# A change to a kernel

A Trainium2 kernel in raw Bass. Each change is traced through the code before it is run; then its result is given, and at the end why.

## The inputs

From the reference program:

~~~python
D_MODEL = 1024
BATCH = 1
SEQ = 256
DEPTH = 1
CONV_WIDTH = 512
CONV_KERNEL = 31
N_HEADS = 8
QK_NOPE_DIM = 64
QK_ROPE_DIM = 32
V_HEAD_DIM = 64
Q_LORA_RANK = 384
KV_LORA_RANK = 256
ROPE_THETA = 10000.0
Q_BLOCK = 128
QK_HEAD_DIM = QK_NOPE_DIM + QK_ROPE_DIM
MLA_WIDTH = N_HEADS * V_HEAD_DIM
D_FF = 2816
FFN_KERNEL = 3
N_BRANCHES = 2
NORM_EPS = 1e-6
IN_SPLITS = (2 * CONV_WIDTH, Q_LORA_RANK, KV_LORA_RANK, QK_ROPE_DIM, N_BRANCHES * D_MODEL)
D_IN = 2 * CONV_WIDTH + Q_LORA_RANK + KV_LORA_RANK + QK_ROPE_DIM + N_BRANCHES * D_MODEL
DEPTH_2 = 2
CHUNK = 64
RMS_EPS = 1e-6
POOL_WINDOWS = (2, 4, 8, 16)
N_POOL_GROUPS = len(POOL_WINDOWS)
POOL_WIDTH = D_MODEL // 2
POOL_GROUP = POOL_WIDTH // N_POOL_GROUPS
CONV_CH = D_MODEL // 2
CONV_K = 3
MIX_IN0 = POOL_WIDTH + 3 * CONV_CH
HEAD_DIM = 64
N_Q_HEADS = D_MODEL // HEAD_DIM
N_KV_HEADS = 2
Q_PER_KV = N_Q_HEADS // N_KV_HEADS
WINDOW = 128
WINDOW_CHUNKS = -(-WINDOW // CHUNK)
N_BUCKETS = 32
MAX_DISTANCE = 128
def setup_inputs(seed=0):
    out = dict(first_inputs(seed))
    for name, value in second_inputs(seed + 1).items():
        if name != "x":
            out[name + "_2"] = value
    return out
def setup_inputs(seed=0):
    import zlib
    import numpy as np
    out = dict(_drawn_inputs(seed))
    spreads = {}
    factors = {'conv_ln_b': 2.702,
     'q_norm_g': 8.0,
     'kv_norm_g': 3.246,
     'ev_norm_ffn_2': 3.09,
     'od_norm_mix_2': 3.952,
     'od_sinks_2': 64.0,
     'od_b_o_2': 10.242,
     'od_norm_ffn_2': 2.67,
     'final_norm_2': 23.222,
     'od_b_qkv_2': 3.76}
    for name, (base, spread) in spreads.items():
        noise = np.random.default_rng([zlib.crc32(name.encode()), seed]).standard_normal(out[name].shape)
        drawn = base * np.exp(spread * noise) if base else spread * noise
        out[name] = __import__('jax').numpy.asarray(drawn.astype(out[name].dtype))
    for name, factor in factors.items():
        out[name] = (out[name] * factor).astype(out[name].dtype)
    return out
~~~

## The kernel

This version passes the check below. Parts that the changes do not touch are left out, as marked.

~~~python
import concourse.bass as bass
from concourse import mybir
from contextlib import ExitStack
import numpy as np
P = 128
T = 256
D = 1024
KD = D // P
CW = 512
TAPS = 31
PADC = TAPS // 2
QR, KVR = 384, 256
# ... lines 13 to 16 left out
NE = 8
FE = 3584
FC = FE // 512
DW = D + 2
# ... lines 21 to 32 left out
        self.at = {}
# ... lines 34 to 48 left out
def spread(first, count, before=0, after=0):
    return [-1] * before + list(range(first, first + count)) + [-1] * after
def make_plan():
    p = Plan()
    at = p.at
# ... lines 54 to 80 left out
    at["v1"] = len(p.jobs)
# ... lines 82 to 103 left out
        at[name] = len(p.jobs)
# ... lines 105 to 143 left out
AT = PLAN.at
# ... lines 145 to 147 left out
WHOLE = [0, 1] + list(range(PLAN.jobs[AT["v1"]][0][0], PLAN.jobs[AT["mla_out"]][0][0]))
# ... lines 149 to 215 left out
def program(nc, wall, x_d, params_d, consts_d, pos_d, onehot_d, relb_d, poolw_d, recip_d, fgain_d,
            mgain_d, scratch, rows_in, rows_out, out_d):
# ... lines 218 to 221 left out
    with ctx:
        top = [(nc.sbuf_base + 63) // 64 * 64]
        def place(name, shape, dt, at=None):
            size = (int(np.prod(shape[1:])) * 4 + 63) // 64 * 64
            off = top[0] if at is None else region + at
            if at is None:
                top[0] += size
            assert at is None or at + size <= region_size, name
            return nc.alloc_sbuf_tensor_at(name, shape, dt, offset=off)
        def sem(name):
            return ctx.enter_context(nc.semaphore(name))
        wraw = place("wraw", [P, NW, GW], f32)
        whi = place("whi", [P, NS, GW], f32r)
        wlo = place("wlo", [P, NS, GW], f32r)
        st = place("st", [P, 2, 16], f32)
        rgain = place("rgain", [P, KD, NE], f32)
        flag = place("flag", [P, 1], i32)
        ah = place("ah", [P, KD, T], f32r)
        al = place("al", [P, KD, T], f32r)
        xres = place("xres", [P, KD, T], f32)
        sq_at = top[0]
        sq = place("sq", [P, KD, T], f32)
        v1 = nc.alloc_sbuf_tensor_at("v1", [P, 2, 512], f32, offset=sq_at)
        rstd = place("rstd", [P, T], f32)
        rlat = place("rlat", [P, T], f32)
        rsq = place("rsq", [P, T], f32)
        ssum = place("ssum", [P, T], f32)
        var = place("var", [P, T], f32)
        par = place("par", [P, NPARAM], f32)
        con = place("con", [P, NCONST], f32)
        ones = place("ones", [P, P], f32)
        gfg = place("gfg", [P, KD], f32)
        nsk = place("nsk", [P, NH2], f32)
        rtm = place("rtm", [P, 2], f32)
        region = top[0]
        region_size = nc.sbuf_usable_end - 64 - region
        KB = 1024
        gates = place("gates", [P, 16, T], f32, 0)
        gsig = gates[:, 12:16, :]
        xg1 = place("xg1", [P, KD, T], f32, 16 * KB)
        lnh = place("lnh", [P, 4, T], f32r, 16 * KB)
        lnl = place("lnl", [P, 4, T], f32r, 20 * KB)
        UP = T + 2 * PADC
        u = place("u", [P, 4, UP], f32, 24 * KB)
        acc = place("acc", [P, 4, T], f32, 28 * KB + 512)
        tq = place("tq", [P, T], f32, 32 * KB + 512)
        cosb = place("cosb", [P, T], f32, 33 * KB + 512)
        sinb = place("sinb", [P, T], f32, 34 * KB + 512)
        kr = place("kr", [P, T], f32, 35 * KB + 512)
        lat = place("lat", [P, 5, T], f32, 36 * KB + 512)
        qhd = place("qhd", [P, 3, T], f32, 51 * KB + 512)
        khd = place("khd", [P, 3, T], f32, 54 * KB + 512)
        prob = place("prob", [P, 2, 2, T], f32, 46 * KB + 512)
        probT = place("probT", [P, 2, 2, T], f32, 57 * KB + 512)
        oh = place("oh", [P, 4, T], f32r, 61 * KB + 512)
        ol = place("ol", [P, 4, T], f32r, 65 * KB + 512)
        posi = place("posi", [P, T], i32, 57 * KB + 512)
        ang = place("ang", [P, 3, T], f32, 58 * KB + 512)
        ropet = place("ropet", [P, 2, T], f32, 61 * KB + 512)
        mh = place("mh", [P, KD, T], f32r, 24 * KB)
        ml = place("ml", [P, KD, T], f32r, 32 * KB)
        fh = place("fh", [P, NF, T], f32r, 24 * KB)
        fl = place("fl", [P, NF, T], f32r, 46 * KB)
        fpad = place("fpad", [P, 2, 2, T + 2], f32, 0)
        facc = place("facc", [P, 2, 2, T], f32, 4 * KB + 128)
        fact = place("fact", [P, 2, T], f32, 8 * KB + 128)
        fprod = place("fprod", [P, 2, T], f32, 10 * KB + 128)
        fside = place("fside", [P, 2, 2, T], f32, 16 * KB)
        fup = place("fup", [P, 2, T], f32, 4 * KB + 128)
        sq2 = place("sq2", [P, 2, T], f32, 8 * KB + 128)
        recip = place("recip", [P, 4, T], f32, 16 * KB)
        poolw = place("poolw", [P, 4, P], f32, 20 * KB)
        onehot = place("onehot", [32, 384], f32, 12 * KB + 256)
        relb = place("relb", [32, NH2], f32, 13 * KB + 768)
        ttab = place("ttab", [NH2, 384], f32, 14 * KB)
        pre = place("pre", [P, 2, T], f32, 0)
        z = place("z", [P, 4, T + 2], f32, 2 * KB)
        zc = place("zc", [P, 4, T], f32, 6 * KB + 128)
        PP = 16 + T
        pu = place("pu", [P, 4, PP], f32, 40 * KB)
        pa = place("pa", [P, PP], f32, 44 * KB + 512)
        pb_ = place("pb", [P, PP], f32, 45 * KB + 768)
        pooled = place("pooled", [P, 4, T], f32, 47 * KB)
        yb = place("yb", [P, 2, T], f32, 51 * KB)
        KX = 384
        oh2 = place("oh2", [P, KD, T], f32r, 0)
        ol2 = place("ol2", [P, KD, T], f32r, 8 * KB)
        btab = place("btab", [P, NH2, KX], f32, 24 * KB)
        q2 = place("q2", [P, KD, T], f32, 48 * KB)
        k2 = place("k2", [P, 2, T], f32, 56 * KB)
        v2 = place("v2", [P, 2, P], f32, 60 * KB)
# ... lines 313 to 319 stand in the diff
        atl = place("atl", [P, 2, 4, P], f32r, 12 * KB + 64)
        htm = place("htm", [P, 2, D], f32, 16 * KB + 64)
        xtm = place("xtm", [P, 2, D], f32, 24 * KB + 128)
        mgain = place("mgain", [P, D + P], f32, 64 * KB + 128)
        hrow = place("hrow", [P, 2, DW], f32, 56 * KB)
        fgain = place("fgain", [P, D], f32, 36 * KB)
        sg = place("sg", [P, 2, 512], f32, 40 * KB)
        act_ = place("act_", [P, 512], f32, 44 * KB)
        lg = place("lg", [P, 2, NE], f32, 46 * KB)
        rank = place("rank", [P, 2, NE], f32, 46 * KB + 64)
        ex = place("ex", [P, 2, NE], f32, 46 * KB + 128)
        rs = place("rs", [P, 16], f32, 46 * KB + 192)
        selm = place("selm", [P, 2, NE], f32, 46 * KB + 256)
        comb = place("comb", [P, 2, NE], f32, 46 * KB + 320)
        row = place("row", [P, 2, NE], f32, 46 * KB + 384)
        spill = place("spill", [P, 2, NE], f32, 46 * KB + 448)
        rr = place("rr", [P, 2, 2], f32, 46 * KB + 512)
        rsum = place("rsum", [P, 2], f32, 46 * KB + 576)
        idx = place("idx", [P, 4], i32, 46 * KB + 640)
        wrow = place("wrow", [P, 4], f32, 46 * KB + 704)
        cnt = place("cnt", [P, NE], f32, 46 * KB + 768)
        tabled = place("tabled", [P, 1], f32, 46 * KB + 832)
        table_ahead = place("table_ahead", [P, 1], f32, 46 * KB + 896)
        sel0 = place("sel0", [P, 2, P], f32, 32 * KB + 256)
        last = place("last", [P, 2, P], f32r, 33 * KB + 256)
        slot = place("slot", [P, 2], f32, 34 * KB + 256)
        cmp1 = place("cmp1", [P, 2, NE, NE], f32, 47 * KB)
        cmp2 = place("cmp2", [P, 2, NE, NE], f32, 47 * KB + 512)
        xgt = place("xgt", [P, D], f32, 48 * KB)
        ysb = place("ysb", [P, D], f32, 52 * KB)
        yrow1 = place("yrow1", [P, 2, D], f32, 56 * KB)
        yrow2 = place("yrow2", [P, 2, D], f32, 16 * KB + 64)
        outb = place("outb", [P, 2, D], f32, 0)
        ylh = place("ylh", [P, D], f32r, 48 * KB)
        yll = place("yll", [P, D], f32r, 8 * KB)
        junk = place("junk", [P, D], f32, 40 * KB)
        psum = ctx.enter_context(nc.psum_tensor("psum", [P, 8, 512], f32))
        bank = [psum[:, i, :] for i in range(8)]
        ident = con[:, CC["ident"]:CC["ident"] + P]
        before = con[:, CC["before"]:CC["before"] + P]
        first_row = con[:, CC["first_row"]:CC["first_row"] + 2 * NE]
        rows0 = mgain[:, D:D + P]
        def pcol(name, i):
            return par[:, COL[name] + i:COL[name] + i + 1]
        w_loaded = [sem(f"w_loaded{i}") for i in range(NW)]
        hi_done, lo_done = sem("hi_done"), sem("lo_done")
        jobs_done = sem("jobs_done")
        granules_used = sem("granules_used")
        drained = [sem(f"drained{i}") for i in range(4)]
        x_loaded, par_loaded, con_loaded = sem("x_loaded"), sem("par_loaded"), sem("con_loaded")
        ones_set = sem("ones_set")
        gain_loaded, first_loaded = sem("gain_loaded"), sem("first_loaded")
        late = sem("late_loaded")
        sq_done, stat_done, stat_read = sem("sq_done"), sem("stat_done"), sem("stat_read")
        var_done, std_done = sem("var_done"), sem("std_done")
        summed, pool_step = sem("summed"), sem("pool_step")
        sq2_done, summed2 = sem("sq2_done"), sem("summed2")
        var2_done, rsq_done, rstd_sqrt = sem("var2_done"), sem("rsq_done"), sem("rstd_sqrt")
        norm_done, values_turned = sem("norm_done"), sem("values_turned")
        table_loaded, f_side, f_pool = sem("table_loaded"), sem("f_side"), sem("f_pool")
        h_hi, h_lo = sem("h_hi"), sem("h_lo")
        xg1_done = sem("xg1_done")
        lat_normed = sem("lat_normed")
        ln_silu, ln_hi, ln_lo = sem("ln_silu"), sem("ln_hi"), sem("ln_lo")
        o_hi, o_lo = sem("o_hi"), sem("o_lo")
        m_sum, m_hi, m_lo = sem("m_sum"), sem("m_hi"), sem("m_lo")
        f_hi, f_lo = sem("f_hi"), sem("f_lo")
        f_act, f_prod, f_tap, f_acc = sem("f_act"), sem("f_prod"), sem("f_tap"), sem("f_acc")
        vstep, astep = sem("vstep"), sem("astep")
        gate_sig, glu_done, gates_sig = sem("gate_sig"), sem("glu_done"), sem("gates_sig")
        conv_step, xc_done, xn_done = sem("conv_step"), sem("xc_done"), sem("xn_done")
        ang_ready, rope_sin, rope_ready = sem("ang_ready"), sem("rope_sin"), sem("rope_ready")
        ang_step = sem("ang_step")
        s_done, neg_done, exp_done, prob_done = sem("s_done"), sem("neg_done"), sem("exp_done"), sem("prob_done")
        max_done = sem("max_done")
        key_biased, query_biased = sem("key_biased"), sem("query_biased")
        value_biased = sem("value_biased")
        tr_done, pt_done, pv_done = sem("tr_done"), sem("pt_done"), sem("pv_done")
        x_new, biased, pads_set = sem("x_new"), sem("biased"), sem("pads_set")
        pre_done, z_done, u_copied = sem("pre_done"), sem("z_done"), sem("u_copied")
# ... lines 400 to 410 left out
        zeros_set, rows_zeroed, dispatched = sem("zeros_set"), sem("rows_zeroed"), sem("dispatched")
        xg_loaded, xgt_mm, xg_hi, xg_lo = sem("xg_loaded"), sem("xgt_mm"), sem("xg_hi"), sem("xg_lo")
        gu_done, parts_used = sem("gu_done"), sem("parts_used")
        silu_done, prod_done = sem("silu_done"), sem("prod_done")
# ... lines 415 to 423 left out
        def wait_job(eng, n):
            eng.wait_ge(jobs_done, n + 1)
# ... lines 426 to 436 left out
        def _(sp):
# ... lines 438 to 451 left out
            def load_expert(E, back, last=False):
                for j in range(2, BODY + 2):
                    g = GD + j
                    if j == 12:
                        sp.wait_ge(y_out, E * 2 + 2)
                        sp.dma_start(rows_out[bass.ds(E * P, P), :], ysb[:]).then_inc(y_stored, 16)
                    if last and j == 20:
                        sp.dma_start(slot[:], rows_in[NE * P:(NE + 1) * P, D:DW]).then_inc(slot_loaded, 16)
                        sp.wait_ge(y_stored, NE * 16 + 16)
                        sp.sem_inc(rows_ready, 1)
                    if j == 30:
                        sp.wait_ge(dispatched, 64)
                        sp.wait_ge(xgt_mm, E * 2 + 2)
                        sp.dma_start(xgt[:], rows_in[bass.ds(E * P + 2 * P, P), 0:D]).then_inc(xg_loaded, 16)
                    sp.wait_ge(lo_done, E * BODY + (GS + j - NW + 1))
                    sp.dma_start(wraw[:, g % NW, :],
                                 wall[bass.ds(E * BODY + (g - back * BODY), 1), :, :].rearrange("g p n -> (g p) n")
                                 ).then_inc(w_loaded[g % NW], 16)
            with sp.Fori(0, NE - 1) as E:
                load_expert(E, 0)
            sp.wait_ge(flag_ready, 1)
            over = sp.value_load(flag[0:1, 0:1])
            with sp.If(over > 0):
                load_expert(NE - 1, 0)
                with sp.Fori(NE, 2 * NE) as E:
                    load_expert(E, NE)
                sp.dma_start(slot[:], rows_in[2 * NE * P:(2 * NE + 1) * P, D:DW]).then_inc(slot_loaded, 16)
                sp.wait_ge(y_stored, 2 * NE * 16 + 16)
                sp.sem_inc(rows_ready, 1)
            with sp.Else():
                load_expert(NE - 1, 0, True)
            for t in range(2):
                sp.wait_ge(fin_out, t + 1)
                sp.dma_start(out_d[t * P:(t + 1) * P, :], outb[:, t, :]).then_inc(stored, 16)
            sp.wait_ge(stored, 32)
        @block.gpsimd
        def _(pool):
            pool.memset(ones[:], 1.0).then_inc(ones_set, 1)
            steps = [0]
            def add(dst, a, b, done):
                nc.gpsimd.tensor_tensor(dst, a, b, ADD).then_inc(done, 1)
            def sum_squares(first):
                for c in range(1, KD):
                    pool.wait_ge(sq_done, first + c + 1)
                    if c == 1:
                        if steps[0]:
                            pool.wait_ge(stat_done, STAT_OF[first])
                        add(ssum[:], sq[:, 0, :], sq[:, 1, :], pool_step)
                    else:
                        pool.wait_ge(pool_step, steps[0])
                        add(ssum[:], ssum[:], sq[:, c, :], summed if c == KD - 1 else pool_step)
                    steps[0] += c < KD - 1
            sum_squares(SQ["x"])
            turned_by = [0]
            def angle(ins):
                ins.then_inc(ang_step, 1)
                turned_by[0] += 1
                pool.wait_ge(ang_step, turned_by[0])
            po = nc.gpsimd
            a0, a1, a2 = ang[:, 0, :], ang[:, 1, :], ang[:, 2, :]
            pool.wait_ge(con_loaded, 32)
            angle(po.tensor_copy(a0, posi[:]))
            angle(po.tensor_scalar(a0, a0, con[:, CC["inv_freq"]:CC["inv_freq"] + 1], None, MUL))
            MAGIC = 12582912.0
            angle(po.tensor_scalar(a1, a0, float(1 / (2 * np.pi)), MAGIC, MUL, ADD))
            angle(po.tensor_scalar(a1, a1, MAGIC, None, SUB))
            two_pi = 2 * np.pi
            c1 = 6.28125
            c2 = float(np.float32(round((two_pi - c1) * 2 ** 22) / 2 ** 22))
            c3 = float(np.float32(two_pi - c1 - c2))
            for part in (c1, c2, c3):
                angle(po.tensor_scalar(a2, a1, -part, None, MUL))
                angle(po.tensor_tensor(a0, a2, a0, ADD))
            PI = 3.1415925
            angle(po.tensor_scalar(a1, a0, PI, -PI, ALU.min, MAX))
            po.tensor_scalar(a2, a1, 0.0, None, MAX)
            angle(po.tensor_scalar(a0, a1, 0.0, None, ALU.min))
            angle(po.tensor_tensor(a2, a2, a0, SUB))
            po.tensor_scalar(a2, a2, -1.0, float(np.pi / 2), MUL, ADD).then_inc(ang_ready, 1)
            pool.wait_ge(rope_sin, 2)
            pool.memset(tq[0:64, :], 1.0)
            angle(po.tensor_copy(cosb[:], ropet[:, 1, :]))
# ... lines 534 to 559 stand in the diff
            pool.dma_start(scratch.rearrange("q h r -> h q r"),
                           ttab[:].rearrange("h (a r) -> h a r", a=1).broadcast_to([NH2, P, 384])
                           ).then_inc(table_rep, 16)
            for c in range(KD):
                pool.wait_ge(sq2_done, c + 1)
                if c:
                    pool.wait_ge(sq_done, SQ["f"] + c + 1)
                    if c == 1:
                        pool.wait_ge(stat_done, STAT_OF[SQ["f"]])
                    else:
                        pool.wait_ge(pool_step, steps[0])
                    add(ssum[:], sq[:, 0, :] if c == 1 else ssum[:], sq[:, c, :], summed if c == KD - 1 else pool_step)
                    steps[0] += c < KD - 1
                if c == 0:
                    nc.gpsimd.tensor_copy(rlat[:], sq2[:, 0, :]).then_inc(summed2, 1)
                else:
                    pool.wait_ge(summed2, c)
                    add(rlat[:], rlat[:], sq2[:, c % 2, :], summed2)
            wait_job(pool, AT["down1"] + KD - 1)
            pool.memset(z[:, :, 0:2], 0.0)
            pool.memset(pu[:, :, 0:16], 0.0)
            pool.memset(pa[:, 0:16], 0.0)
            pool.memset(pb_[:, 0:16], 0.0).then_inc(edges_set, 1)
            pool.wait_ge(late, 32)
            pool.wait_ge(edges_set, 1)
            windows = [0]
            def window(ins):
                ins.then_inc(window_step, 1)
                windows[0] += 1
                pool.wait_ge(window_step, windows[0])
            for q in range(4):
                i = 3 - q
                pool.wait_ge(u_copied, q + 1)
                src, dst = pu[:, i, :], pa
                for step in range(i + 1):
                    sh = 1 << step
                    window(nc.gpsimd.tensor_tensor(dst[:, 16:PP], src[:, 16:PP], src[:, 16 - sh:PP - sh], ADD))
                    src, dst = dst, (pb_ if dst is pa else pa)
                window(nc.gpsimd.tensor_tensor(dst[:, 16:PP], src[:, 16:PP], recip[:, i, :], MUL))
                nc.gpsimd.tensor_tensor(pooled[:, i, :], dst[:, 16:PP], pu[:, i, 16:PP], SUB).then_inc(pooled_done, 1)
                pool.wait_ge(pooled_done, q + 1)
            for name in ("h4", "od"):
                sum_squares(SQ[name])
            pool.wait_ge(table_rep, 16)
            wait_job(pool, AT["k2"] - 1)
            skew = NH2 * 384 - 1
            low, high = slice(0, 64), slice(64, P)
            for first_head in (0, NH2 // 2):
                for part, first, cols, src in ((low, 0, slice(128, 320), 127), (high, 64, slice(192, KX), 127 + 64),
                                               (low, 0, slice(0, 64), 255), (high, 64, slice(0, 128), 255)):
                    width = cols.stop - cols.start
                    pool.dma_start(btab[part, first_head:first_head + NH2 // 2, cols],
                                   bass.AP(scratch.tensor, first * skew + src + first_head * 384,
                                           [[skew, 64], [384, NH2 // 2], [1, width]])
                                   ).then_inc(bias_rest if first_head else bias_ready, 16)
            pool.wait_ge(x_new, TAKEN[AT["w_o"]])
            pool.dma_start(mgain[:], mgain_d).then_inc(gains_loaded, 16)
            pool.dma_start(fgain[:], fgain_d).then_inc(gains_loaded, 16)
            pool.wait_ge(con_loaded, 32)
            nc.gpsimd.tensor_copy(hrow[:, :, D:D + 2], con[:, CC["token"]:CC["token"] + 4].rearrange("p (t c) -> p t c", t=2)
                                  ).then_inc(rows_scaled, 1)
            pool.wait_ge(rows_scaled, 3)
            pool.wait_ge(idx_ready, 1)
# ... lines 623 to 628 stand in the diff
            pool.wait_ge(rows_ready, 1)
            for t in range(2):
                for r, dst in enumerate((yrow1, yrow2)):
                    i = 2 * t + r
                    pool.indirect_dma_start(out=dst[:, t, :], out_offset=None, in_=rows_out,
                                            in_offset=bass.IndirectOffsetOnAxis(ap=idx[:, i:i + 1], axis=0)
                                            ).then_inc(row_back[i], 16)
            pool.wait_ge(slot_loaded, 16)
            for t in range(2):
                nc.gpsimd.tensor_scalar(last[:, t, :], rows0, slot[:, t:t + 1], None, ALU.is_equal).then_inc(last_ready, 1)
        @block.tensor
        def _(pe):
            stat = [0]
            def three(out, lh, ll, rh, rl, start, stop):
                nc.tensor.matmul(out, lh, rh, start=start, stop=False)
                nc.tensor.matmul(out, lh, rl, start=False, stop=False)
                return nc.tensor.matmul(out, ll, rh, start=False, stop=stop)
            waited = {}
            def once(s, value):
                if waited.get(s.name, 0) < value:
                    pe.wait_ge(s, value)
                    waited[s.name] = value
            def piece(i, xh, xl, ready=None, moving=None):
                n, tiles, ends_job, ends_granule = PIECES[i]
                if tiles[0] == PLAN.jobs[n][0] and n >= 4:
                    wait_drained(pe, n - 4)
                last = len(PLAN.jobs[n]) - 1
                for g, off, k in tiles:
                    once(lo_done, TURN[g] + 1)
                    if ready is not None:
                        once(*ready(k))
                    s = TURN[g] % NS
                    first_k, last_k = k == PLAN.jobs[n][0][2], k == PLAN.jobs[n][last][2]
                    if moving is None:
                        mm = three(jb(n), whi[:, s, off:off + P], wlo[:, s, off:off + P], xh[:, k, :], xl[:, k, :],
                                   first_k, last_k)
                    else:
                        t = slice(moving * P, moving * P + P)
                        mm = three(bank[n % 4][:, :], xh[:, k, t], xl[:, k, t], whi[:, s, off:off + 512],
                                   wlo[:, s, off:off + 512], first_k, last_k)
                if ends_job:
                    mm.then_inc(jobs_done, 1)
                elif ends_granule:
                    mm.then_inc(granules_used, 1)
            at_piece = [0]
            def job(n, xh, xl, ready=None, moving=None):
                while at_piece[0] < len(PIECES) and PIECES[at_piece[0]][0] == n:
                    piece(at_piece[0], xh, xl, ready, moving)
                    at_piece[0] += 1
            def whole_job(n, x, ready):
                if n >= 4:
                    wait_drained(pe, n - 4)
                for g, off, k in PLAN.jobs[n]:
                    once(first_loaded, 16)
                    if n:
                        once(w_loaded[g % NW], 16 * (g // NW + 1))
                    once(*ready(k))
                    mm = nc.tensor.matmul(jb(n), wraw[:, g % NW, off:off + P], x[:, k, :], start=(k == 0),
                                          stop=(k == PLAN.jobs[n][-1][2]))
                mm.then_inc(jobs_done, 1)
                at_piece[0] += 1
            def whole_values(t):
                n = AT["v1"] + t
                wait_drained(pe, n - 4)
                for g, off, k in PLAN.jobs[n]:
                    once(w_loaded[g % NW], 16 * (g // NW + 1))
                    once(lat_normed, 3 + k + 1)
                    mm = nc.tensor.matmul(bank[n % 4][:, :], lat[:, 3 + k, t * P:(t + 1) * P],
                                          wraw[:, g % NW, off:off + 512], start=(k == 0), stop=(k == 1))
                mm.then_inc(jobs_done, 1)
                at_piece[0] += 1
            def job_pair(n, xh, xl, ready):
                for last in (False, True):
                    for m in (n, n + 1):
                        if not last:
                            wait_drained(pe, m - 4)
                        for g, off, k in PLAN.jobs[m][KD - 1:] if last else PLAN.jobs[m][:KD - 1]:
                            once(lo_done, TURN[g] + 1)
                            once(*ready(k))
                            s = TURN[g] % NS
# ... lines 709 to 770 left out
            def weigh(p):
# ... lines 772 to 774 left out
                for kt in range(2):
                    for a in range(2):
                        half = slice(64 * a, 64 * a + 64)
                        mm = nc.tensor.matmul(bank[6][half, 0:T], v1[:, kt, (2 * p + a) * 64:(2 * p + a + 1) * 64],
# ... lines 779 to 1008 left out
            def expert(E):
# ... lines 1010 to 1017 left out
                def turn(c):
                    pe.wait_ge(prod_done, E * FC + (c + 1))
# ... lines 1020 to 1036 left out
                for j, (kind, c, half) in enumerate(MOE):
# ... lines 1038 to 1043 left out
                    elif kind == "U":
                        if half == 0 and c >= 1:
                            turn(c - 1)
                        if half == 0 and c >= 2:
                            pe.wait_ge(prod_done, E * FC + (c - 1))
# ... lines 1049 to 1077 left out
        def _(act):
# ... lines 1079 to 1155 left out
            for t in range(2):
                n = AT["v1"] + t
                wait_job(act, n)
                sc.activation(v1[:, t, :], bank[n % 4], ACT.Copy).then_inc(drained[n % 4], 1)
# ... lines 1160 to 1370 left out
            def expert(E):
# ... lines 1372 to 1384 left out
                def silu(c):
                    act.wait_ge(gu_done, E * 2 * FC + (2 * c + 1))
                    if c >= 2:
                        act.wait_ge(prod_done, E * FC + (c - 1))
# ... lines 1389 to 1427 left out
        def _(v):
# ... lines 1429 to 1485 left out
            link(ve.tensor_tensor(rgain[:], par[:, COL["router"]:COL["router"] + KD * NE].rearrange("p (k e) -> p k e", k=KD),
                                  par[:, COL["od_norm_ffn_2"]:COL["od_norm_ffn_2"] + KD].rearrange("p (k a) -> p k a", a=1)
                                  .broadcast_to([P, KD, NE]), MUL))
# ... lines 1489 to 1525 left out
            v.wait_ge(rope_ready, 1)
# ... lines 1527 to 1782 left out
            def before_exp(p):
# ... lines 1784 to 1793 left out
                sinks = par[:, COL["sinks"] + 2 * p:COL["sinks"] + 2 * p + 2].rearrange("p (a t) -> p a t", t=1
                                                                                       ).broadcast_to([P, 2, 2])
                nsinks = nsk[:, 2 * p:2 * p + 2].rearrange("p (a t) -> p a t", t=1).broadcast_to([P, 2, 2])
# ... lines 1797 to 1885 left out
            other = lg[:].rearrange("p t (a j) -> p t a j", a=1).broadcast_to([P, 2, NE, NE])
            mine = lg[:].rearrange("p t (e a) -> p t e a", a=1).broadcast_to([P, 2, NE, NE])
            jl = con[:, CC["jless"]:CC["jless"] + 64].rearrange("p (a e j) -> p a e j", a=1, e=NE).broadcast_to([P, 2, NE, NE])
# ... lines 1889 to 1927 left out
            def weights():
# ... lines 1929 to 1932 left out
                link(ve.tensor_tensor(comb[:], ex[:], rs[:, 6:8].rearrange("p (t a) -> p t a", a=1).broadcast_to([P, 2, NE]), MUL))
                for r in range(2):
                    link(ve.tensor_tensor(ex[:], row[:], rr[:, :, r:r + 1].broadcast_to([P, 2, NE]), ALU.is_equal))
# ... lines 1936 to 1941 left out
            def expert(E):
                def product(c):
                    v.wait_ge(gu_done, E * 2 * FC + (2 * c + 2))
                    v.wait_ge(silu_done, E * FC + (c + 1))
                    ve.tensor_tensor(act_[:], bank[2 + c % 2], sg[:, c % 2, :], MUL).then_inc(prod_done, 1)
# ... lines 1947 to 2009 left out
def pack_weights(w):
    wall = np.zeros((GD + NE * BODY + 2, P, GW), np.float32)
# ... lines 2012 to 2031 left out
def pack_params(a):
# ... lines 2033 to 2039 left out
    parts["sinks"] = np.broadcast_to(a["od_sinks_2"][0][None, :], (P, NH2))
    return np.ascontiguousarray(np.concatenate([parts[n] for n, _ in PARAMS], axis=1))
def constants():
    c = np.zeros((P, NCONST), np.float32)
# ... lines 2044 to 2062 left out
def window_counts():
    t = np.arange(T)
    r = np.stack([1.0 / np.minimum(t + 1, w) for w in (2, 4, 8, 16)]).astype(np.float32)
    return np.ascontiguousarray(np.broadcast_to(r[None], (P, 4, T)))
def kernel(**inputs):
# ... lines 2068 to 2073 left out
    arrays = {
# ... lines 2075 to 2078 left out
        "positions": np.ascontiguousarray(np.broadcast_to(a["positions"], (P, T))),
# ... lines 2080 to 2083 left out
        "final_gain": np.ascontiguousarray(np.broadcast_to(a["final_norm_2"][None, :], (P, D))),
        "expert_gain": np.ascontiguousarray(np.broadcast_to(np.concatenate([a["od_norm_ffn_2"][0], np.arange(P, 2 * P, dtype=np.float32)]),
# ... lines 2086 to 2091 left out
    rows_in = nc.dram_tensor("expert_rows", ((2 * NE + 2) * P, DW), mybir.dt.float32, kind="Internal").ap()
    rows_out = nc.dram_tensor("expert_outs", ((2 * NE + 1) * P, D), mybir.dt.float32, kind="Internal").ap()
    program(nc, *args, scratch, rows_in, rows_out, out)
    r = _run(nc, [arrays], core_ids=[0])
    return np.asarray(r.results[0]["out_0"]).reshape(1, T, D)
~~~

## The check

Each version is built for the chip and then run in the instruction-level simulator with its race detector on. The run must end, and the outputs must be finite and agree with the reference within bounds. A version can fail by a data race, a semaphore race, a deadlock, NaN or inf, wrong values, a read of memory that it has not written, or a refusal by the build. The simulator fills memory that was never written with NaN and refuses most reads of bytes that still belong to an earlier tile. The race detector takes semaphore waits and drains, with what follows from them, as order. Queue order serves between TensorE's matmuls and transposes, except in the row-tile case below; on another engine it does not order a compute instruction's write after an earlier compute instruction's read, whatever the distance. It also counts as data races, when nothing orders them, two engines on one PSUM bank and 32-partition quadrant, reads included; two matmuls from different row tiles of one tiling mode into one bank and quadrant; and two Pool instructions in which different Q7 cores both read or both write the same 16 partitions, the cores being counted from each operand's start partition. A wait on an engine's compute instruction covers its earlier compute instructions. Most reads of SBUF or PSUM bytes last written under another tensor's name are refused, padding included.

## Change 1, to the kernel above

~~~diff
--- before.py
+++ after.py
@@ -313,7 +313,7 @@
         kk = place("kk", [P, 3, T], f32, 64 * KB)
         s2 = place("s2", [P, 2, 2, KX], f32, 64 * KB)
         p2T = place("p2T", [P, 2, 2, KX], f32, 16 * KB)
-        zeros = place("zeros", [P, D], f32, 20 * KB)
+        zeros = place("zeros", [P, DW], f32, 41 * KB + 512)
         xgh = place("xgh", [P, KD, P], f32r, 64)
         xgl = place("xgl", [P, KD, P], f32r, 4 * KB + 64)
         ath = place("ath", [P, 2, 4, P], f32r, 8 * KB + 64)
@@ -534,26 +534,25 @@
             angle(po.tensor_scalar(sinb[:], ropet[:, 0, :], con[:, CC["sign"]:CC["sign"] + 1], None, MUL))
             po.tensor_copy(tq[64:96, :], cosb[64:96, :])
             po.tensor_copy(tq[96:128, :], sinb[96:128, :]).then_inc(rope_ready, 1)
+            pool.wait_ge(rope_ready, 1)
+            pool.memset(zeros[:], 0.0).then_inc(zeros_set, 1)
+            pool.wait_ge(zeros_set, 1)
+            wait_job(pool, AT["v1"] + 1)
+            pool.dma_start(rows_in[P:, :].rearrange("(b p) d -> p b d", p=P),
+                           zeros[:].rearrange("p (a d) -> p a d", a=1).broadcast_to([P, 2 * NE + 1, DW])
+                           ).then_inc(rows_zeroed, 16)
+            pool.dma_start(rows_out[NE * P:, :].rearrange("(b p) d -> p b d", p=P),
+                           zeros[:, 0:D].rearrange("p (a d) -> p a d", a=1).broadcast_to([P, NE + 1, D])
+                           ).then_inc(rows_zeroed, 16)
+            pool.wait_ge(rows_zeroed, 32)
             pool.wait_ge(m_sum, KD)
             pool.dma_start(onehot[:], onehot_d).then_inc(table_loaded, 16)
             pool.dma_start(relb[:], relb_d).then_inc(table_loaded, 16)
             sum_squares(SQ["h2"])
-            pool.memset(zeros[:], 0.0).then_inc(zeros_set, 1)
-            pool.wait_ge(zeros_set, 1)
-            pool.dma_start(rows_in[P:, D:DW].rearrange("(b p) d -> p b d", p=P),
-                           zeros[:, 0:DW - D].rearrange("p (a d) -> p a d", a=1).broadcast_to([P, 2 * NE + 1, DW - D])
-                           ).then_inc(rows_zeroed, 16)
-            pool.dma_start(rows_in[P:, 0:D].rearrange("(b p) d -> p b d", p=P),
-                           zeros[:].rearrange("p (a d) -> p a d", a=1).broadcast_to([P, 2 * NE + 1, D])
-                           ).then_inc(rows_zeroed, 16)
-            pool.dma_start(rows_out[NE * P:, :].rearrange("(b p) d -> p b d", p=P),
-                           zeros[:].rearrange("p (a d) -> p a d", a=1).broadcast_to([P, NE + 1, D])
-                           ).then_inc(rows_zeroed, 16)
             for i in range(2 * NF):
                 pool.wait_ge(f_side, i + 1)
                 add(facc[:, i // 2 % 2, i % 2, :], facc[:, i // 2 % 2, i % 2, :], fside[:, i // 2 % 2, i % 2, :], f_pool)
             pool.wait_ge(f_pool, 2 * NF)
-            pool.wait_ge(rows_zeroed, 48)
             pool.dma_start(recip[:], recip_d).then_inc(late, 16)
             pool.dma_start(poolw[:], poolw_d).then_inc(late, 16)
             pool.wait_ge(table_out, 1)
@@ -623,6 +622,8 @@
             for t in range(2):
                 for r in range(2):
                     i = 2 * t + r
+                    if i:
+                        pool.wait_ge(prod_done, i)
                     pool.indirect_dma_start(out=rows_in, out_offset=bass.IndirectOffsetOnAxis(ap=idx[:, i:i + 1], axis=0),
                                             in_=hrow[:, t, :], in_offset=None).then_inc(dispatched, 16)
             pool.wait_ge(dispatched, 64)
~~~

### Trace

1. The diff, hunk by hunk.
- Hunk 1: `zeros` grows from [P, 1024] at 20 KB to [P, DW] = [P, 1026] at 41 KB + 512.
- Hunk 2, added: after the rope work, Pool waits for `rope_ready`, clears `zeros`, waits for job v1+1, issues two DMAs (`rows_in`, `rows_out`) with `rows_zeroed` reaching 32, and waits for it.
- Hunk 2, removed: the old memset, three zeroing DMAs, and `wait_ge(rows_zeroed, 48)` before `recip`/`poolw`.
- Hunk 3: dispatch DMAs i = 1, 2, 3 now first wait for `prod_done` >= i.

2. Bytes of `zeros`. The offset is 41*1024+512 = 42496. The size 1026*4 = 4104 rounds to 4160, so it ends at 46656. At that time `lat` starts at 36.5 KB and holds 5 KB, ending at 42496 exactly. `prob` starts at 47616. `acc`, `tq`, `cosb`, `sinb` and `kr` end by 36.5 KB, and `qhd` and above start at 51.5 KB. Nothing of the attention phase shares bytes with `zeros`. The top of the region is untouched, so the placement assert holds.

3. Who writes 42496..46656 later? `fh` starts at 24 KB. With D_FF = 2816, taking NF as 22 tiles of 128, it ends at 46 KB = 47104, so it overlaps `zeros`. Could the FFN write `fh` while the zero DMAs still read? Pool waits `rows_zeroed` >= 32 before `wait_ge(m_sum, KD)` and before `sum_squares(SQ["h2"])`. The FFN's norm uses the sum whose last add increments `summed`, and `fh` comes from the matmul results normed with it. The order DMA landed, Pool add, norm, `fh` is carried by semaphores. `pu` (40 KB), `pa`, `btab`, `sg`, `act_` and `junk` come later still. `ml` ends at 40 KB, and the `fl` base of 46 KB lies above 46656. Closed by the position of the `rows_zeroed` wait.

4. Is the memset ordered and complete before the DMA? `pool.memset(zeros[:], 0.0).then_inc(zeros_set, 1)`, then `wait_ge(zeros_set, 1)`. The Trainium skill (GPSIMD Engine Reference) says completion of a writing instruction means the data has landed in SBUF, and that Pool instructions alone are no barrier between Q7 cores. The wait supplies that order. The neighbour before it, the copy into `tq[96:128]`, increments `rope_ready`, on which Pool now waits. It is incremented once in the printed code and also awaited by `v.wait_ge(rope_ready, 1)`, so a second waiter at value 1 is harmless. All 1026 columns are written under the name `zeros`.

5. DMA shapes. `rows_in` has (2*8+2)*128 = 2304 rows. From row 128, 2176 rows = 17 blocks = 2*NE+1, each 1026 wide, matching the broadcast [128, 17, 1026]. `rows_out` has 17*128 = 2176 rows. From 1024, 1152 = 9 blocks = NE+1, matching `zeros[:, 0:D]` broadcast to 9. Only the source repeats. The last dim is contiguous on both sides and partitions stay in dim 0. The former 2-column DMA is absorbed by the 1026-wide row, so coverage is unchanged. Two DMAs give 32, which equals the wait. No printed line waits for 48 any more.

6. Can `wait_job(pool, AT["v1"] + 1)` hang? It needs `jobs_done` >= AT["v1"]+2. `whole_values(t)` needs `w_loaded`, `lat_normed` >= 5 and drained banks. Does Pool owe anything to that? In Pool's program the work between the rope and `m_sum` was empty before, and the rope tables are already signalled. Jobs up to v1 therefore need nothing that Pool does after this point. The zero DMAs wait on nothing else. Closed.

7. The removed 48 wait guarded old `zeros` (20..24 KB) against `poolw` (20..22 KB). With `zeros` gone from there, what other tenants exist? `xg1` (16..24 KB) and `lnl` (20..24 KB) belong to the mixer before `m_sum`. `recip` (16..20 KB) shares with `fside`, whose reads are the Pool adds closed by `wait_ge(f_pool, 2 * NF)`. That wait remains, and `f_side` is downstream of the mixer. No open access.

8. DRAM order. Pool waited for both zero DMAs long before the scatters, so zeroing and scatter of `rows_in` are ordered. `rows_out` block NE, zeroed at this point, is stored by SP only at the end of the experts, far downstream of Pool's wait.

9. Dispatch. i = 0 goes out at once, i = 1 after `prod_done` >= 1, i = 2 after 2, i = 3 after 3. `prod_done` is incremented only by `ve.tensor_tensor(act_[:], ...)` in the printed lines, values E*FC + c + 1. Expert 0 gives 1..7, so three products of expert 0 must finish with only 1 to 3 scatters issued. Is this a cycle? SP waits `dispatched` >= 64 only at j == 30, in E = 0 to load rows 256..383, the block of expert 1. For expert 0 the block is rows 128..255. `rows0` carries exactly `np.arange(P, 2 * P)`, and a tile `sel0` [P, 2, P] exists beside it, which fits a selection of expert 0's rows by matmul from `htm`, without DRAM. The lines that build expert 0's input are left out, so a hidden early `dispatched` wait cannot be excluded.

10. Can product 3 finish before granule 30 is loaded? Product c = 2 needs the G and U granules of c = 0, 1, 2, with halves 0 and 1: 12 granules. With the down granules of one or two earlier chunks that is about 16, all under 30. SP loads j = 2..29 on `lo_done` alone, apart from `y_out` >= 2 at j = 12, which is unchanged and independent of `dispatched`. MOE itself is left out, but the halves put the third product well before 30. At that point `dispatched` reaches 64 and SP goes on. The middle trip E = 3 and the last find 64 already met.

11. Longer life of `hrow` and `idx`. `hrow` holds 57344..65552 and is now read during expert 0. `xgt` ends at 52 KB, `ysb` at 56 KB, and `mgain` starts at 64 KB + 128 = 65664. `yrow1` at 56 KB is written by Pool after `rows_ready`, behind `wait_ge(dispatched, 64)`. `idx` at 46 KB + 640 is 16 bytes. `act_` ends at 46 KB, and `wrow` at 46 KB + 704 is separate. `sg` and `junk` end at 44 KB. No overwrite is found.

12. Semaphore race on `prod_done`: one engine increments it in order and no clear is printed, so thresholds 1..3 each have one possible meeting.

13. Weighing. No fault is found in the printed lines. The riskiest new access is the scatter delayed behind `prod_done`; it closes because the only printed `dispatched` wait outside Pool is at j == 30, beyond the third product. The residual risk is a deadlock in unseen expert 0 setup. The second risk, `fh` over `zeros`, is closed by `wait_ge(rows_zeroed, 32)` ahead of the h2 sums. The forecast is a pass.

Verdict before the run: it passes the check (chance of passing: 83 in 100).

### Result

The version passed the check. It also gave the right result on a Trainium2 chip.

## Why change 1 passed

A near version failed with a data race:

~~~text
RaceCondition: Serialization hazard (Pool instruction with Q7 core 0 writing SBUF partitions 64-79 then Pool instruction with Q7 core 4 writing SBUF partitions 64-79): the earlier instruction is Pool instruction #32 and engine Pool is only synchronized with Pool instructions through #31 when the current instruction issues; two Q7 cores both reading, or both writing, the same 16 SBUF partitions at the same time can corrupt data and hang the Pool engine (seen on trn2 hardware). Make the Pool engine wait for the earlier instruction's completion before it issues the current one.
Earlier instruction:
[cut]
~~~

From that version to this one:

~~~diff
--- before.py
+++ after.py
@@ -535,4 +535,5 @@
             po.tensor_copy(tq[64:96, :], cosb[64:96, :])
             po.tensor_copy(tq[96:128, :], sinb[96:128, :]).then_inc(rope_ready, 1)
+            pool.wait_ge(rope_ready, 1)
             pool.memset(zeros[:], 0.0).then_inc(zeros_set, 1)
             pool.wait_ge(zeros_set, 1)
~~~

The most fragile place is the boundary between the rope copies and the moved memset. `po.tensor_copy(tq[64:96, :], cosb[64:96, :])` starts at partition 64, so Q7 core 0 writes partitions 64-79. `pool.memset(zeros[:], 0.0)` starts at partition 0, so core 4 writes those same 16 partitions. The bytes differ, because `tq` and `zeros` do not overlap, but the hazard is about cores and partitions. This is exactly the pair of cores in the near version's message. Its instruction #32 is the `tq[64:96, :]` copy: the message is cut before it names the instruction, but no other Pool instruction printed before the memset starts at partition 64. The copy to `tq[96:128, :]` would meet the memset in the same way, core 0 against core 6.

The line between the versions is `pool.wait_ge(rope_ready, 1)`. The second copy increments `rope_ready`, and the check's rule that a wait on an engine's compute instruction covers its earlier compute instructions extends it to the first copy. The rule on two cores comes from the check and the message. The GPSIMD page supplies the mechanism: successive Pool instructions are no barrier between cores.

The other risks close as well: `zeros` at 42496 to 46656 is free during attention, `pool.wait_ge(rows_zeroed, 32)` precedes the h2 sums that lead to `fh`, and the delayed scatters passed in the run.

The trace in hindsight. Step 8 misplaces a store: in the printed lines SP stores `rows_out` block NE in trip E = NE, the first of `sp.Fori(NE, 2 * NE)`, which runs only when `over > 0`, not at the end of the experts; the store is still far downstream of Pool's wait. Step 4 decided it, but only partly: it cites the missing barrier between Q7 cores and notes that Pool now waits on `rope_ready`. It then checks only that this second waiter is "harmless". It never counts cores from start partition 64 against start 0, so it does not say what the wait prevents, and step 13 ranks other places as the risks.

Steps 9 and 10 rested on left-out lines: the use of `sel0` for expert 0 and the count of "12 granules" before the third product were guesses. Step 6 also relied on unprinted engine code. The pass settles that `prod_done` >= 1, 2, 3 is reached without a deadlock and that the job wait ends. The separate chip run gave the right result.

To carry over. When a full-height Pool instruction is moved next to Pool instructions that start at a nonzero partition, count the Q7 cores from each operand's start partition. Look for a Pool wait that covers the earlier ones, even when the tensors share no bytes.
